# A change to a kernel

A Trainium2 kernel in Tile for eight cores. Each change is traced through the code before it is run; then its result is given, and at the end why.

## The inputs

From the reference program:

~~~python
D_MODEL = 1024
BATCH = 1
SEQ = 256
DEPTH = 2
GRID_W = 64
CTX_LEN = 256
N_MIXERS = 2
EPS = 1e-6
NA_HEADS = 16
NA_HEAD_DIM = D_MODEL // NA_HEADS
WIN_H = 8
WIN_W = 16
HG_HEADS = 8
HG_EXPAND = 128
HG_FDIM = HG_HEADS * HG_EXPAND
HG_HEAD_V = D_MODEL // HG_HEADS
CHUNK = 64
D_FF = -(-(8 * D_MODEL) // (3 * 256)) * 256
N_NA_LAYERS = (DEPTH + 1) // 2
N_HG_LAYERS = DEPTH // 2
kernel_name = 'hybrid_na_hgrn2_dit_block'
_drawn_inputs = setup_float32
def setup_float32(seed: int = 0) -> dict:
    key = jax.random.key(0)
    ks = jax.random.split(key, 20)
    f32 = jnp.float32
    def w(k, shape, fan_in):
        return jax.random.normal(k, shape, f32) * fan_in ** -0.5
    def gain(k, shape):
        return 1.0 + 0.02 * jax.random.normal(k, shape, f32)
    return {
        'x': jax.random.normal(ks[0], (BATCH, SEQ, D_MODEL), f32),
        'c': jax.random.normal(ks[1], (BATCH, D_MODEL), f32),
        'ctx': jax.random.normal(ks[2], (BATCH, CTX_LEN, D_MODEL), f32),
        'c_ctx': jax.random.normal(ks[3], (D_MODEL,), f32),
        'ada_w': w(ks[4], (DEPTH, D_MODEL, 6 * D_MODEL), D_MODEL),
        'ada_b': 0.02 * jax.random.normal(ks[5], (DEPTH, 6 * D_MODEL), f32),
        'norm1_g': gain(ks[6], (DEPTH, D_MODEL)),
        'norm2_g': gain(ks[7], (DEPTH, D_MODEL)),
        'na_w_qkv': w(ks[8], (N_NA_LAYERS, D_MODEL, 3 * D_MODEL), D_MODEL),
        'na_w_o': w(ks[9], (N_NA_LAYERS, D_MODEL, D_MODEL), D_MODEL),
        'na_q_gain': gain(ks[10], (N_NA_LAYERS, NA_HEAD_DIM)),
        'na_k_gain': gain(ks[11], (N_NA_LAYERS, NA_HEAD_DIM)),
        'na_rpb': 0.2 * jax.random.normal(ks[12], (N_NA_LAYERS, NA_HEADS, 2 * WIN_H - 1, 2 * WIN_W - 1), f32),
        'hg_w_in': w(ks[13], (N_HG_LAYERS, D_MODEL, 3 * HG_FDIM + 2 * D_MODEL), D_MODEL),
        'hg_lower': 0.5 * jax.random.normal(ks[14], (DEPTH, 2, HG_FDIM), f32),
        'hg_norm_g': gain(ks[15], (N_HG_LAYERS, HG_HEAD_V)),
        'hg_w_o': w(ks[16], (N_HG_LAYERS, D_MODEL, D_MODEL), D_MODEL),
        'ffn_w_in': w(ks[17], (DEPTH, D_MODEL, 2 * D_FF), D_MODEL),
        'ffn_w_out': w(ks[18], (DEPTH, D_FF, D_MODEL), D_FF),
    }
def setup_float32(seed=0):
    import zlib
    import numpy as np
    out = dict(_drawn_inputs(seed))
    spreads = {}
    factors = {'norm1_g': 6.269,
     'norm2_g': 2.964,
     'na_q_gain': 8.0,
     'na_k_gain': 8.0,
     'na_rpb': 7.759,
     'hg_lower': 5.12,
     'hg_norm_g': 7.36}
    for name, (base, spread) in spreads.items():
        noise = np.random.default_rng([zlib.crc32(name.encode()), seed]).standard_normal(out[name].shape)
        drawn = base * np.exp(spread * noise) if base else spread * noise
        out[name] = jnp.asarray(drawn.astype(out[name].dtype))
    for name, factor in factors.items():
        out[name] = (out[name] * factor).astype(out[name].dtype)
    return out
def setup_inputs():
    return {k: jnp.asarray(v).astype(jnp.bfloat16) for k, v in setup_float32(0).items()}
~~~

## The kernel

This version passes the check below. Parts that the changes do not touch are left out, as marked.

~~~python
import numpy as np
import ml_dtypes
from concourse import mybir
import concourse.bass as bass
BF = mybir.dt.bfloat16
F32 = mybir.dt.float32
I32 = mybir.dt.int32
U16 = mybir.dt.uint16
ACT = mybir.ActivationFunctionType
ALU = mybir.AluOpType
AX = mybir.AxisListType.X
G8 = [list(range(8))]
C8 = ("core_a", "core_b", "hbm")
D = 1024
T = 256
FF = 352
FFT = ((0, 128), (128, 128), (256, 96))
EPS = 1e-6
NEG = -30000.0
def input_shard_spec():
    return {
        "c": (None, C8),
# ... lines 23 to 36 left out
    kc = np.arange(64)
# ... lines 38 to 44 left out
        same = (t[:, None] >> (l + 1)) == (t[None] >> (l + 1))
# ... lines 46 to 48 left out
def kernel(tc, ins, outs):
    nc = tc.nc
    V, S, P, PE, SY = nc.vector, nc.scalar, nc.gpsimd, nc.tensor, nc.sync
    def full(h):
        return h[tuple(slice(None) for _ in h.shape)]
    ins = {k: full(h) for k, h in ins.items()}
# ... lines 55 to 59 left out
    with contextlib.ExitStack() as es:
# ... lines 61 to 63 left out
        tiles = {}
        def T1(shape, dt, name):
            if name not in tiles:
                tiles[name] = cp.tile(shape, dt, name=name)
            return tiles[name]
        def psum(shape, tag, bufs, dt=F32):
            return pp.tile(shape, dt, name=tag, tag=tag, bufs=bufs)
        def mm(shape=(128, 512)):
            return psum(list(shape), "mm", 4)
        def ms(shape=(128, 512)):
            return psum(list(shape), "ms", 2)
        def warm(n, cols=512):
            for _ in range(n):
                PE.matmul(wps[:, 0:cols], lhsT=wsrc[:, 0:128], rhs=wsrc[:, 0:cols], start=True, stop=True)
        def table(func):
            S.activation(dact[:], wsrc[:, 0:1], func)
        def W(shape, dt, tag, bufs=2):
            return wk.tile(shape, dt, name=tag, tag=tag, bufs=bufs)
# ... lines 82 to 88 left out
        def wload(dst, src):
            d = SY.dma_start(out=dst, in_=src)
            if len(chain) >= 3:
                tc.add_manual_dep(d.ins, chain[-3].ins.name, mybir.DependencyInfo(mybir.DependencyClass.Sync, mybir.DependencyReason.DATA), reason="pace")
            chain.append(d)
# ... lines 94 to 96 left out
        ada = T1([128, 6144], BF, "ada")
        ada0, ada0b = ada[:, 0:2048], ada[:, 2048:6144]
        ada1 = T1([128, 6144], BF, "ada1")
        hh_all = T1([128, 2 * 8 * 2 * (T + 2)], BF, "hh_all")
        hh = [hh_all[:, 4128 * s:4128 * s + 4128].rearrange("p (k e t) -> p k e t", k=8, e=2) for s in range(2)]
        whg = hh_all[:, 0:5120].rearrange("p (k j n) -> p k j n", k=8, j=5)
# ... lines 103 to 107 left out
        S.dma_start(out=rowa[0:1, :], in_=ins["c"])
        S.dma_start(out=rowa[1:2, :], in_=ins["c_ctx"].rearrange("(o n) -> o n", o=1))
# ... lines 110 to 125 left out
        V.tensor_copy(out=ident_f[:], in_=ident)
        names = iter(range(100))
        def exchange(dst, src, repeat=None, rearrange=None):
            with tc.collective(replica_groups=G8, shared_outs=[dst[:]], sems=1, stream="x%d" % next(names)) as cc:
                (recv,) = cc.sems
                inc = cc.remote_dma_broadcast_einops(dst[:], src[:], remote_sem=recv, repeat=repeat, rearrange=rearrange)
                cc.wait_inc(recv, inc, acquire=[dst[:]])
        warm(9)
        cps = ms()
        PE.matmul(cps[:, 0:2], lhsT=rowa[0:2, :], rhs=cst[0:2, 0:2], start=True, stop=True)
        cf = T1([128, 2], F32, "cf")
        S.activation(cf[:], cps[:, 0:2], ACT.Silu)
        table(ACT.Exp)
        cs = T1([128, 2, 2], BF, "cs")
        V.tensor_copy(out=cs[:, 0], in_=cf[:])
        V.tensor_tensor(out=cs[:, 1], in0=cf[:], in1=cs[:, 0], op=ALU.subtract)
        def mod_products(ada, n):
            mp = ms([128, n, 2, 2])
            for j in range(n):
                PE.matmul(mp[:, j], lhsT=ada[:, 128 * j:128 * j + 128], rhs=cs[:].rearrange("p e v -> p (e v)"), start=True, stop=True)
            return mp
        mp = mod_products(ada0, 16)
        mAs = T1([128, 16, 2], F32, "mAs")
        V.tensor_copy(out=mAs[:], in_=mp[:, :, 1])
# ... lines 150 to 152 left out
        exchange(mAr, mAs[:].rearrange("p m v -> p (m v)"), repeat="R p f -> S p R f")
        xT = [T1([128, 8, T], BF, "xT%d" % s) for s in range(2)]
        ssx = T1([128, 2, 2], F32, "ssx")
        junk = W([128, D], BF, "junk", 1)
        def transpose_x(s, k2):
            xp = mm([128, 2, T])
            for e in range(2):
                k = 2 * k2 + e
                for j in range(2):
                    PE.matmul(xp[:, e, 128 * j:128 * j + 128], lhsT=xin[s][j][:, 128 * k:128 * k + 128], rhs=ident, start=True, stop=True)
            if k2 % 2:
                S.copy(out=xT[s][:, 2 * k2:2 * k2 + 2], in_=xp[:])
            else:
                V.tensor_copy(out=xT[s][:, 2 * k2:2 * k2 + 2], in_=xp[:])
        def token_sum(s, j):
            S.activation(junk[:], xin[s][j], ACT.Square, accum_out=ssx[:, s, j:j + 1])
        token_sum(1, 0)
        for k2 in range(4):
            transpose_x(1, k2)
        vpa = ms()
        PE.matmul(vpa[:, 0:26], lhsT=rowa[0:26, :], rhs=cst[0:26, 0:26], start=True, stop=True)
        cola = T1([128, 26], F32, "cola")
        V.tensor_copy(out=cola[:], in_=vpa[:, 0:26])
        token_sum(1, 1)
        transpose_x(0, 0)
        transpose_x(0, 1)
        mA = T1([128, 16, 2], F32, "mA")
        V.tensor_reduce(out=mA[:].rearrange("p m v -> p (m v)"), in_=mAr[:].rearrange("p r f -> p f r"), axis=AX, op=ALU.add)
        V.tensor_tensor(out=mA[:], in0=mA[:], in1=cola[:, 2:18].unsqueeze(2).to_broadcast([128, 16, 2]), op=ALU.add)
        aA = T1([128, 8, 2], F32, "aA")
        V.scalar_tensor_tensor(aA[:], mA[:, 8:16], 1.0, cola[:, 18:26].unsqueeze(2).to_broadcast([128, 8, 2]), op0=ALU.add, op1=ALU.mult)
        transpose_x(0, 2)
        transpose_x(0, 3)
        wqkv = T1([128, 8, 3, 128], BF, "wqkv")
        for j in (1, 0, 2):
            wload(wqkv[:, :, j], ins["na_w_qkv"][0].rearrange("(k p) n -> p k n", p=128)[:, :, bass.ds(pid * 128 + j * D, 128)])
# ... lines 189 to 209 left out
        def load_ffn(i, win, wout):
            for kh in range(2):
                for j in range(2):
                    wload(win[:, 4 * kh:4 * kh + 4, j],
                          ins["ffn_w_in"][i].rearrange("(k p) n -> p k n", p=128)[:, 4 * kh:4 * kh + 4, bass.ds(pid * FF + j * 8 * FF, FF)])
            wload(wout[:, 0:2], ins["ffn_w_out"][i][0:256, :].rearrange("(t p) n -> p t n", p=128))
            wload(wout[0:96, 2], ins["ffn_w_out"][i][256:352, :])
        win0 = T1([128, 8, 2, FF], BF, "win")
        wout0 = T1([128, 3, D], BF, "wout")
        load_ffn(0, win0, wout0)
        win1 = ada[:, 0:8 * 2 * FF].rearrange("p (k j n) -> p k j n", k=8, j=2)
        wout1 = wqkv[:].rearrange("p k j n -> p (k j n)").rearrange("p (t n) -> p t n", t=3)
        warm(2)
        X = [T1([128, T], F32, "X0"), T1([128, T], F32, "X1")]
        for s in (1, 0):
            P.tensor_copy(out=X[s][:], in_=xT[s][:, bass.ds(pidp, 1), :].rearrange("p o t -> p (o t)"))
        def prep_hi(s):
            V.tensor_copy(out=hh[s][:, :, 0, T], in_=mA[:, 0:8, s])
            V.tensor_tensor(out=hh[s][:, :, 1, T], in0=mA[:, 0:8, s], in1=hh[s][:, :, 0, T], op=ALU.subtract)
            for k in range(8):
                a = aA[:, k, s:s + 1]
                hi = hh[s][:, k, 0, 0:T]
                if k % 4 == 0:
                    V.tensor_scalar(hi, xT[s][:, k], a, None, op0=ALU.mult)
                else:
                    S.mul(out=hi, in_=xT[s][:, k], mul=a)
        def prep_lo(s):
            for k in range(8):
                V.scalar_tensor_tensor(hh[s][:, k, 1, 0:T], xT[s][:, k], aA[:, k, s:s + 1], hh[s][:, k, 0, 0:T], op0=ALU.mult, op1=ALU.subtract)
        def finish(gen):
            while True:
                try:
                    next(gen)
                except StopIteration as e:
                    return e.value
        def weave(a, b):
            live = [a, b, b]
            while live:
                for g in list(live):
                    if g in live:
                        try:
                            next(g)
                        except StopIteration:
                            live = [x for x in live if x is not g]
        def rsqrt_small(x, n, tag):
            return finish(rsqrt_steps(x, n, tag))
        def rsqrt_steps(x, n, tag):
            yi = W([128, n], I32, tag + "i")
            V.tensor_single_scalar(yi[:], x.bitcast(I32), 1, op=ALU.logical_shift_right)
            yield
            V.tensor_scalar(yi[:], yi[:], -1.0, float(0x5F3759DF), op0=ALU.mult, op1=ALU.add)
            yield
            y = yi[:].bitcast(F32)
            for it in range(2):
                t = W([128, n], F32, tag + "t", 3)
                V.scalar_tensor_tensor(t[:], y, -0.5, y, op0=ALU.mult, op1=ALU.mult)
                yield
                V.tensor_tensor(out=t[:], in0=t[:], in1=x, op=ALU.mult)
                yield
                y2 = W([128, n], F32, tag + "y", 4)
                V.scalar_tensor_tensor(y2[:], t[:], 1.5, y, op0=ALU.add, op1=ALU.mult)
                yield
                y = y2[:]
            return y
        def hilo(r, n, tag):
            rh = W([128, 2, n], BF, tag)
            V.tensor_copy(out=rh[:, 0], in_=r)
            V.tensor_tensor(out=rh[:, 1], in0=r, in1=rh[:, 0], op=ALU.subtract)
            return rh
        def rstd_cols(ss, n, m=2, src=None):
            return finish(rstd_steps(ss, n, m, src))
        def rstd_steps(ss, n, m=2, src=None):
            V.tensor_scalar(ss, ss if src is None else src, 1.0 / n, EPS, op0=ALU.mult, op1=ALU.add)
            yield
            r = yield from rsqrt_steps(ss, m, "nw%d" % m)
            return r, hilo(r, m, "rh%d" % m)
        def spread(rh, o=0, sbuf=True):
            rb = ms()
            for j in range(2):
                for e in range(2):
                    PE.matmul(rb[:, 128 * j:128 * j + 128], lhsT=rh[:, e, o + j:o + j + 1].to_broadcast([128, 128]), rhs=ident, start=(e == 0), stop=(e == 1))
            if not sbuf:
                return rb
            rbc = W([128, T], F32, "rbc", 3)
            S.copy(out=rbc[:], in_=rb[:, 0:T])
            return rbc
        PW = 262
        def gather_send(s, a, sh, name):
            return gather_out(gather_prep(s, a, sh), name)
        def gather_prep(s, a, sh):
            payu = W([128, PW], U16, "pay")
            pay = payu[:].bitcast(BF)
            sq = W([128, T], BF, "sq")
            S.activation(sq[:], X[s][:], ACT.Square)
            V.tensor_scalar(pay[:, 0:T], X[s][:], a[:, s:s + 1], None, op0=ALU.mult)
            V.tensor_copy(out=pay[:, T:T + 1], in_=sh)
            V.memset(pay[:, T + 1:T + 2], 0.0)
            return payu, pay, sq
        def gather_out(prep, name):
            payu, pay, sq = prep
            sp = ms()
            for j in range(2):
                PE.matmul(sp[:, j:j + 1], lhsT=sq[:, 128 * j:128 * j + 128], rhs=ones_b[:, 0:1], start=True, stop=True)
            V.tensor_copy(out=pay[:, T + 2:T + 6].bitcast(F32), in_=sp[:, 0:2])
            evu = T1([128, 8, PW], U16, name)
            exchange(evu, payu, repeat="R p f -> S p R f")
            return evu[:].bitcast(BF)
        def gather_stats(ev):
            return finish(gather_steps(ev))
        def gather_steps(ev):
            ss = W([128, 2], F32, "ss")
            V.tensor_reduce(out=ss[:], in_=ev[:, :, T + 2:T + 6].bitcast(F32).rearrange("p r j -> p j r"), axis=AX, op=ALU.add)
            yield
            return (yield from rstd_steps(ss[:], D))
        def proj(ev, w, m=128):
            ps = mm()
            for k in range(8):
                PE.matmul(ps[:m, 0:T + 1], lhsT=w(k), rhs=ev[:, k, 0:T + 1], start=(k == 0), stop=(k == 7))
            return ps
        def proj_v(ev, w):
            ps = mm([128, 3, 128])
            for k in range(8):
                PE.matmul(ps[:, 2], lhsT=ev[:, k, T:T + 1].to_broadcast([128, 128]), rhs=w(k), start=(k == 0), stop=(k == 7))
            for j in range(2):
                for k in range(8):
                    PE.matmul(ps[:, j], lhsT=ev[:, k, 128 * j:128 * j + 128], rhs=w(k), start=(k == 0), stop=(k == 7))
            return ps
        def take_v(ps, rstd, dst):
            bv = W([128, 128], F32, "bv")
            S.copy(out=bv[:], in_=ps[:, 2])
            for j in range(2):
                V.scalar_tensor_tensor(dst[:, j], ps[:, j], rstd[:, j:j + 1], bv[:], op0=ALU.mult, op1=ALU.add)
        def scaled(ps, rbc, m=128, tag="tsc", bufs=3):
            t = W([128, T], F32, tag, bufs)
            V.tensor_tensor(out=t[:m], in0=ps[:m, 0:T], in1=rbc[:m], op=ALU.mult)
            b = W([128, 1], F32, tag + "b", bufs)
            V.tensor_copy(out=b[:m], in_=ps[:m, T:T + 1])
            return t, b
        def mod_send(ada, m, name):
            mp = mod_products(ada, 8 * m)
            snd = T1([128, 8, m, 2], F32, name + "_s")
            V.tensor_copy(out=snd[:], in_=mp[:, :, 1].rearrange("p (m s) v -> p s m v", s=8))
            V.tensor_tensor(out=snd[:], in0=snd[:], in1=mp[:, :, 0].rearrange("p (m s) v -> p s m v", s=8), op=ALU.add)
            rcv = T1([128, 8, m * 2], F32, name + "_r")
            exchange(rcv, snd[:].rearrange("p s m v -> p s (m v)"), rearrange="R p S f -> S p R f")
            return rcv
        def mod_take(rcv, m, name, bias):
            md = T1([128, m, 2], F32, name)
            V.tensor_reduce(out=md[:].rearrange("p m v -> p (m v)"), in_=rcv[:].rearrange("p r f -> p f r"), axis=AX, op=ALU.add)
            V.tensor_tensor(out=md[:], in0=md[:], in1=bias.unsqueeze(2).to_broadcast([128, m, 2]), op=ALU.add)
            return md
        def amul(sc, g, name):
            a = T1([128, 2], F32, name)
            V.tensor_scalar(a[:], sc, 1.0, g, op0=ALU.add, op1=ALU.mult)
            return a
        bias = T1([128, 2, 6, 64], BF, "bias")
        P.tensor_tensor(out=bias[:], in0=braw[:], in1=valid.unsqueeze(1).unsqueeze(1).to_broadcast([128, 2, 6, 64]), op=ALU.mult)
        P.tensor_tensor(out=bias[:], in0=bias[:], in1=negm.unsqueeze(1).unsqueeze(1).to_broadcast([128, 2, 6, 64]), op=ALU.add)
        colb = T1([128, 22], F32, "colb")
        nrm2 = [colb[:, 0:1], colb[:, 1:2]]
        hgn = colb[:, 6:7]
        gq = T1([128, 1], F32, "gq")
        qT = [T1([128, 2, T], BF, "qT%d" % s) for s in range(2)]
        kT = T1([128, 2, 2, T], BF, "kT")
        vv = T1([128, 4, 128], BF, "vv")
        heads2 = cst[:, 128:256:64]
        prep_hi(1)
        prep_lo(1)
        prep_hi(0)
        token_sum(0, 0)
        token_sum(0, 1)
        prep_lo(0)
        rx, rhx = rstd_cols(ssx[:].rearrange("p s j -> p (s j)"), D, 4)
        rstds = [rx[:, 0:2], rx[:, 2:4]]
        def qk_mm(s, which, fill=0):
            ps = mm()
            for k in range(8):
                if fill:
                    warm(1, fill)
                for e in range(2):
                    PE.matmul(ps[:, 0:T + 1], lhsT=wqkv[:, k, which], rhs=hh[s][:, k, e, 0:T + 1], start=(k + e == 0), stop=(k + e == 8))
            return ps
        def qk_sq(s, which, ps, rbc):
            t, b = scaled(ps, rbc, tag="tqk%d" % which, bufs=2)
            sq = W([128, T], BF, "qsq", 4)
            S.activation(sq[:], t[:], ACT.Square, bias=b[:])
            return t, b, sq
        def qk_stats(sqs):
            st = ms([128, 2, 2, 2, 2])
            for s in range(2):
                for which in range(2):
                    for j in range(2):
                        PE.matmul(st[:, s, which, j], lhsT=sqs[s][which][2][:, 128 * j:128 * j + 128], rhs=heads2, start=True, stop=True)
            ss = W([128, 16], F32, "ss16", 1)
            V.tensor_scalar(ss[:], st[:].rearrange("p s w j h -> p (s w j h)"), 1.0 / 64, EPS, op0=ALU.mult, op1=ALU.add)
            return hilo(rsqrt_small(ss[:], 16, "n16"), 16, "rh16")
        def qk_wide(s, rh):
            rw = W([128, 2, 8, 64], BF, "rw8")
            V.tensor_copy(out=rw[:, 0], in_=rh[:, 0, 8 * s:8 * s + 8].unsqueeze(2).to_broadcast([128, 8, 64]))
            S.copy(out=rw[:, 1], in_=rh[:, 1, 8 * s:8 * s + 8].unsqueeze(2).to_broadcast([128, 8, 64]))
            return rw
        def qk_spread(rw):
            rb = ms([128, 2, T])
            for which in (1, 0):
                for j in range(2):
                    c = 4 * which + 2 * j
                    for e in range(2):
                        PE.matmul(rb[:, which, 128 * j:128 * j + 128], lhsT=rw[:, e, c:c + 2].rearrange("p h f -> p (h f)"), rhs=ident, start=(e == 0), stop=(e == 1))
            return rb
        def qk_norm(s, sqs, rb):
            for which in (1, 0):
                t, b, _ = sqs[which]
                V.scalar_tensor_tensor(t[:], t[:], b[:], rb[:, which], op0=ALU.add, op1=ALU.mult)
            S.copy(out=kT[:, 0, s], in_=sqs[1][0][:])
            S.mul(out=qT[s][:, 0], in_=sqs[0][0][:], mul=gq[:])
            V.tensor_tensor(out=kT[:, 1, s], in0=sqs[1][0][:], in1=kT[:, 0, s], op=ALU.subtract)
            V.scalar_tensor_tensor(qT[s][:, 1], sqs[0][0][:], gq[:], qT[s][:, 0], op0=ALU.mult, op1=ALU.subtract)
        k1 = qk_mm(1, 1, 128)
        q1 = qk_mm(1, 0)
        v1 = proj_v(hh[1][:, :, 0], lambda k: wqkv[:, k, 2])
        k0 = qk_mm(0, 1)
        rbc1 = spread(rhx, 2)
        rbc0 = spread(rhx, 0)
        sk1 = qk_sq(1, 1, k1, rbc1)
# ... lines 434 to 439 left out
        sqs = ((sq0, sk0), (sq1, sk1))
        rh = qk_stats(sqs)
        vpb = ms()
        PE.matmul(vpb[:, 0:22], lhsT=rowb[0:22, :], rhs=cst[0:22, 0:22], start=True, stop=True)
        mBr = mod_send(ada0b, 4, "modB")
        warm(5)
        rw0, rw1 = qk_wide(0, rh), qk_wide(1, rh)
        rb0, rb1 = qk_spread(rw0), qk_spread(rw1)
        warm(4)
        V.tensor_copy(out=colb[:], in_=vpb[:, 0:22])
        V.tensor_scalar(gq[:], colb[:, 20:21], colb[:, 21:22], 0.125, op0=ALU.mult, op1=ALU.mult)
        qk_norm(0, sqs[0], rb0)
        qk_norm(1, sqs[1], rb1)
        take_v(v0, rstds[0], vv[:, 0:2])
        for j in (3, 4, 0, 1, 2):
            wload(whg[:, :, j], ins["hg_w_in"][0].rearrange("(k p) n -> p k n", p=128)[:, :, bass.ds(pid * 128 + j * D, 128)])
        oT = psum([128, 2, T], "oT", 1)
# ... lines 457 to 467 left out
        def att_exp(u, sc):
            nk = 512 if u[0] == 0 else 256
            mx = W([128, 1], F32, "mx", 4)
            V.tensor_reduce(out=mx[:], in_=sc[:, 0:nk], axis=AX, op=ALU.max, negate=True)
            pr = W([128, 512], BF, "pr", 3)
            sm = W([128, 1], F32, "sm", 4)
            S.activation(pr[:, 0:nk], sc[:, 0:nk], ACT.Exp, bias=mx[:], accum_out=sm[:])
            return pr, sm
        def att_transpose(u, st):
            pr, sm = st
            nt = 4 if u[0] == 0 else 2
            V.reciprocal(out=sm[:], in_=sm[:])
            dg = W([128, 128], BF, "dgb", 3)
            V.tensor_scalar(dg[:], ident, sm[:], None, op0=ALU.mult)
            pt = ms()
            for n in range(nt):
                PE.matmul(pt[:, 128 * n:128 * n + 128], lhsT=pr[:, 128 * n:128 * n + 128], rhs=dg[:], start=True, stop=True)
            pts = W([128, 512], BF, "pts", 3)
            S.copy(out=pts[:, 0:128 * nt], in_=pt[:, 0:128 * nt])
            return pts
        def att_out(u, pts):
            s, h, i = u
            hs = slice(64 * h, 64 * h + 64)
            kts = (0, 1, 2, 3) if s == 0 else (2, 3)
            for n, kt in enumerate(kts):
                PE.matmul(oT[hs, s, 128 * i:128 * i + 128], lhsT=vv[:, kt, hs], rhs=pts[:, 128 * n:128 * n + 128],
                          start=(n == 0), stop=(n == len(kts) - 1))
        def o_send(s, name):
            ob = W([128, T], BF, "ob")
            V.tensor_copy(out=ob[:], in_=oT[:, s])
            ev = T1([128, 8, T], BF, name)
            exchange(ev, ob, repeat="R p f -> S p R f")
            return ev
        def residual(s, ev, w, g):
            ps = mm()
            for k in range(8):
                PE.matmul(ps[:, 0:T], lhsT=w(k), rhs=ev[:, k], start=(k == 0), stop=(k == 7))
            V.scalar_tensor_tensor(X[s][:], ps[:, 0:T], g, X[s][:], op0=ALU.mult, op1=ALU.add)
# ... lines 506 to 509 left out
        for t in range(n + 2):
# ... lines 511 to 515 left out
                pts[t - 1] = att_transpose(units[t - 1], sts[t - 1])
            if t - 2 >= 0:
                att_out(units[t - 2], pts[t - 2])
                if t - 2 == 4:
                    mCr = mod_send(ada1[:], 6, "modC")
                if t - 2 == 3:
                    evo[0] = o_send(0, "evo0")
        modB = mod_take(mBr, 4, "modB", colb[:, 9:13])
        a2 = amul(modB[:, 2, :], nrm2[0], "a2")
        evo[1] = o_send(1, "evo1")
        table(ACT.Silu)
        residual(0, evo[0], lambda k: wo[:, k], modB[:, 0, 0:1])
        evf0 = gather_send(0, a2, modB[:, 1, 0:1], "f0g")
        warm(3)
        class Ffn:
            def __init__(self, s, ev, win, wout):
                self.s, self.ev, self.win, self.wout = s, ev, win, wout
                self.act = W([128, 3, T], BF, "act")
            def stats(self):
                ss = W([128, 2], F32, "ss")
                c = V.tensor_reduce(out=ss[:], in_=self.ev[:, :, T + 2:T + 6].bitcast(F32).rearrange("p r j -> p j r"), axis=AX, op=ALU.add)
                self.rh = rstd_cols(ss[:], D)[1]
                return c
            def half(self, t, j):
                o, m = FFT[t]
                return proj(self.ev, lambda k: self.win[:, k, j, o:o + m], m)
            def pre_a(self, t, ps):
                m = FFT[t][1]
                ta, ba = scaled(ps, self.rbc, m)
                sa = W([128, T], F32, "sa")
                S.activation(sa[:m], ta[:m], ACT.Silu, bias=ba[:m])
                return sa
            def pre_u(self, t, ps):
                return scaled(ps, self.rbc, FFT[t][1], "tsu", 2)
            def post(self, t, sa, u):
                m = FFT[t][1]
                V.scalar_tensor_tensor(self.act[:m, t], u[0][:m], u[1][:m], sa[:m], op0=ALU.add, op1=ALU.mult)
            def up01(self, pa=None):
                p0 = [pa or self.half(0, 0), self.half(0, 1)]
                p1 = [self.half(1, 0)]
                self.rbc = spread(self.rh)
                p1.append(self.half(1, 1))
                s0 = self.pre_a(0, p0[0]), self.pre_u(0, p0[1])
                s1 = self.pre_a(1, p1[0])
                self.post(0, *s0)
                return s1, self.pre_u(1, p1[1])
            def up2(self, s1, between=None):
                pa = self.half(2, 0)
                if between:
                    between()
                pu = self.half(2, 1)
                sa = self.pre_a(2, pa)
                if s1:
                    self.post(1, *s1)
                self.post(2, sa, self.pre_u(2, pu))
            def down(self):
                snd = W([128, 8, T], BF, "snd")
                pss = [mm([128, 2, T]) for _ in range(4)]
                def part(q, e, t):
                    m = FFT[t][1]
                    o = 128 * (2 * q + e)
                    PE.matmul(pss[q][:, e], lhsT=self.wout[:m, t, o:o + 128], rhs=self.act[:m, t], start=(t == 0), stop=(t == 2))
                for q in range(4):
                    part(q, 0, 0)
                    part(q, 0, 1)
                for q in range(4):
                    part(q, 0, 2)
                    for t in range(3):
                        part(q, 1, t)
                    (V.tensor_copy if q % 2 else S.copy)(out=snd[:, 2 * q:2 * q + 2], in_=pss[q][:])
                exchange(recv[self.s], snd, rearrange="R p S f -> S p R f")
            def down_half(self, j):
                js = slice(128 * j, 128 * j + 128)
                snd = W([128, 8, 128], BF, "sndh")
                for b in range(2):
                    ps = mm([128, 4, 128])
                    for i in range(4):
                        o = 128 * (4 * b + i)
                        for t, (_, m) in enumerate(FFT):
                            PE.matmul(ps[:, i], lhsT=self.wout[:m, t, o:o + 128], rhs=self.act[:m, t, js], start=(t == 0), stop=(t == 2))
                    (V.tensor_copy if b else S.copy)(out=snd[:, 4 * b:4 * b + 4], in_=ps[:])
                rcv = xin4[:, j].rearrange("p (r t) -> p r t", r=8)
                exchange(rcv, snd, rearrange="R p S f -> S p R f")
                return rcv
            def take(self, g):
                residual(self.s, recv[self.s], lambda k: ident, g)
        residual(1, evo[1], lambda k: wo[:, k], modB[:, 0, 1:2])
        prep = gather_prep(1, a2, modB[:, 1, 1:2])
# ... lines 604 to 612 left out
        modC = mod_take(mCr, 6, "modC", colb[:, 13:19])
# ... lines 614 to 618 left out
        s1 = f1.up01()
        f0.take(modB[:, 3, 0:1])
        prep = gather_prep(0, a3, modC[:, 0, 0:1])
# ... lines 622 to 624 left out
        evl = evs[0]
        nlb = T1([128, 2], F32, "nlb")
        dl = T1([128, 2], F32, "dl")
        V.tensor_tensor(out=dl[:], in0=colb[:, 2:4], in1=colb[:, 4:6], op=ALU.subtract)
        S.activation(dl[:], dl[:], ACT.Tanh, scale=0.5)
        V.tensor_scalar(nlb[:], dl[:], 1.0, 0.25, op0=ALU.add, op1=ALU.mult)
        nnlb = T1([128, 2], F32, "nnlb")
        V.tensor_scalar(nnlb[:], nlb[:], -1.0, None, op0=ALU.mult)
        def gates_take(pss, rbc, kk, ff):
            finish(gates_steps(pss, rbc, kk, ff))
        def gates_steps(pss, rbc, kk, ff):
            ts = []
            for d in range(2):
                t = W([128, T], F32, "tgt%d" % d, 1)
                V.tensor_tensor(out=t[:], in0=pss[d][:, 0:T], in1=rbc[:], op=ALU.mult)
                b = W([128, 1], F32, "tgb%d" % d, 2)
                V.tensor_scalar(b[:], pss[d][:, T:T + 1], 0.5, None, op0=ALU.mult)
                S.activation(t[:], t[:], ACT.Tanh, bias=b[:], scale=0.5)
                ts.append(t)
                yield
            for d in range(2):
                t = ts[d]
                V.tensor_scalar(kk[:, d], t[:], nnlb[:, d:d + 1], nlb[:, d:d + 1], op0=ALU.mult, op1=ALU.add)
                yield
                V.tensor_scalar(ff[:, d], kk[:, d], -1.0, 1.0, op0=ALU.mult, op1=ALU.add)
                yield
        kl = T1([128, 2, T], F32, "kl")
        fl = T1([128, 2, T], F32, "fl")
        vl = T1([128, 2, 128], BF, "vl")
        qs = T1([128, T], F32, "qs")
        gs = T1([128, T], F32, "gs")
        rstl, rhl = gather_stats(evl)
        f1.down()
        pss = [proj(evl, lambda k: whg[:, k, 3 + d]) for d in range(2)]
        rbl = spread(rhl)
        f1.take(modB[:, 3, 1:2])
        prep = gather_prep(1, a3, modC[:, 0, 1:2])
        pq = proj(evl, lambda k: whg[:, k, 0])
        evc = gather_out(prep, "g3c")
        gates_take(pss, rbl, kl, fl)
        t, b = scaled(pq, rbl)
        S.activation(qs[:], t[:], ACT.Silu, bias=b[:])
        pv = proj_v(evl, lambda k: whg[:, k, 1])
# ... lines 668 to 676 left out
        S.copy(out=X4[:, 1], in_=kl[:, 1])
        V.tensor_tensor(out=X4[:, 0], in0=qs[:], in1=fl[:, 0], op=ALU.mult)
        V.tensor_tensor(out=X4[:, 3], in0=qs[:], in1=fl[:, 1], op=ALU.mult)
        S.copy(out=X4[:, 2], in_=kl[:, 0])
        qk0 = T1([128, 2, T], BF, "qk0")
        S.copy(out=qk0[:, 0], in_=qs[:])
        V.tensor_tensor(out=qk0[:, 1], in0=kl[:, 0], in1=kl[:, 1], op=ALU.add)
# ... lines 684 to 687 left out
        def level_scores(hb):
            for j in range(2):
                js = slice(128 * j, 128 * j + 128)
                ap_ = mm([128, 4, 128])
                for l in range(4):
                    q_ = qks[4 * hb + l]
                    PE.matmul(ap_[:, l], lhsT=q_[:, 1, js], rhs=q_[:, 0, js], start=True, stop=True)
                V.tensor_tensor(out=am[j][:, 4 * hb:4 * hb + 4], in0=ap_[:], in1=lev[:, 4 * hb:4 * hb + 4], op=ALU.mult)
        def level(l):
# ... lines 697 to 700 left out
            Qv = qk[:].rearrange("p c (n e h) -> p c n e h", e=2, h=h)
            tv = tots[l][:].rearrange("p c (n e) -> p c n e", e=2)
            S.copy(out=Qv[:, :, :, 1], in_=Xv[:, 0:2, :, 1])
            P.tensor_copy(out=Qv[:, 1, :, 0], in_=Xv[:, 2, :, 0])
            P.tensor_copy(out=Qv[:, 0, :, 0], in_=Xv[:, 3, :, 0])
            qks.append(qk)
            if l < 7:
                bc = [tv[:, :, :, e].unsqueeze(3).to_broadcast([128, 2, nb, h]) for e in range(2)]
# ... lines 709 to 721 left out
        kc, fc = kf[:, 0:2], kf[:, 2:4]
        vc = T1([128, 2, 128], BF, "vc")
        def levels(ls):
            for l in ls:
                yield from level(l)
        def context():
            rstc, rhc = yield from gather_steps(evc)
            pss = [proj(evc, lambda k: whg[:, k, 3 + d]) for d in range(2)]
            rbcc = spread(rhc)
            pvc = proj_v(evc, lambda k: whg[:, k, 1])
            yield
            yield from gates_steps(pss, rbcc, kc, fc)
            take_v(pvc, rstc, vc)
            yield
            kds = []
            for d in range(2):
                pr = W([128, T], F32, "prd")
                V.memset(pr[:, T - 1:T] if d == 0 else pr[:, 0:1], 1.0)
                if d == 0:
                    V.tensor_tensor_scan(out=pr[:, T - 2::-1], data0=fc[:, 0, T - 1:0:-1], data1=zer[:, 0:T - 1], initial=1.0, op0=ALU.mult, op1=ALU.add)
                else:
                    V.tensor_tensor_scan(out=pr[:, 1:T], data0=fc[:, 1, 0:T - 1], data1=zer[:, 0:T - 1], initial=1.0, op0=ALU.mult, op1=ALU.add)
                yield
                kd = W([128, T], BF, "kd")
                V.tensor_tensor(out=kd[:], in0=kc[:, d], in1=pr[:], op=ALU.mult)
                kds.append(kd)
                yield
            return kds
        def late_values():
            t, b = scaled(pg, rbl)
            S.activation(gs[:], t[:], ACT.Silu, bias=b[:])
            yield
            take_v(pv, rstl, vl)
            yield
        out_ = []
        def extras():
            yield from late_values()
            out_.append((yield from context()))
        def all_levels():
            yield from levels(range(4))
            level_scores(0)
            yield
            yield from levels(range(4, 8))
            level_scores(1)
            yield
        weave(all_levels(), extras())
        kds = out_[0]
# ... lines 769 to 773 left out
        S.copy(out=ab[:], in_=ap_[:, 0:2])
        ops = psum([128, 2, T], "oT", 1)[:, 0]
        PE.matmul(ops, lhsT=wsrc[:, 0:128], rhs=wsrc[:, 0:T], start=True, stop=False)
# ... lines 777 to 793 left out
            PE.matmul(ops, lhsT=Sst[d][:], rhs=qe[:, d], start=False, stop=(d == 1))
        osq = W([128, T], BF, "osq")
        S.activation(osq[:], ops, ACT.Square)
        V.scalar_tensor_tensor(gs[:], ops, hgn, gs[:], op0=ALU.mult, op1=ALU.mult)
        hp = ms()
        for j in range(2):
            PE.matmul(hp[:, j:j + 1], lhsT=osq[:, 128 * j:128 * j + 128], rhs=ones_b[:, 0:1], start=True, stop=True)
        ss = W([128, 2], F32, "ss")
        warm(5)
        rb = spread(rstd_cols(ss[:], 128, 2, hp[:, 0:2])[1], 0, False)
        oh = W([128, T], BF, "ob")
        V.tensor_tensor(out=oh[:], in0=gs[:], in1=rb[:, 0:T], op=ALU.mult)
        evo1 = T1([128, 8, T], BF, "evo1")
        exchange(evo1, oh, repeat="R p f -> S p R f")
# ... lines 808 to 816 left out
        S.copy(out=xt[:], in_=xtp[:, 0:T])
        fl_ = Ffn(0, evf, win1, wout1)
        warm(8)
        fl_.stats()
        fl_.up2(fl_.up01())
        rcvs = [fl_.down_half(j) for j in range(2)]
        fo = T1([128, 2, 128], BF, "fo")
        fin = evo[0][:].rearrange("p r (j f) -> p (r j f)", j=2).rearrange("p (j r f) -> p j r f", j=2, r=8)
# ... lines 825 to 833 left out
~~~

## The check

Each version is built for the chip and then run in the instruction-level simulator with its race detector on. The run must end, and the outputs must be finite and agree with the reference within bounds. A version can fail by a data race, a semaphore race, a deadlock, NaN or inf, wrong values, a read of memory that it has not written, or a refusal by the build. The simulator fills memory that was never written with NaN and refuses most reads of bytes that still belong to an earlier tile. Tile gives a tile its slot at its first write; tiles of one tag take their slots in the order in which the code first writes them, while other ready work may be reordered; a deadlock over slots is found when the kernel is built.

## Change 1, to the kernel above

~~~diff
--- before.py
+++ after.py
@@ -130,7 +130,7 @@
                 (recv,) = cc.sems
                 inc = cc.remote_dma_broadcast_einops(dst[:], src[:], remote_sem=recv, repeat=repeat, rearrange=rearrange)
                 cc.wait_inc(recv, inc, acquire=[dst[:]])
-        warm(9)
+        warm(7)
         cps = ms()
         PE.matmul(cps[:, 0:2], lhsT=rowa[0:2, :], rhs=cst[0:2, 0:2], start=True, stop=True)
         cf = T1([128, 2], F32, "cf")
@@ -154,35 +154,33 @@
         xT = [T1([128, 8, T], BF, "xT%d" % s) for s in range(2)]
         ssx = T1([128, 2, 2], F32, "ssx")
         junk = W([128, D], BF, "junk", 1)
-        def transpose_x(s, k2):
+        def transpose_x(s, k2, dve):
             xp = mm([128, 2, T])
             for e in range(2):
                 k = 2 * k2 + e
                 for j in range(2):
                     PE.matmul(xp[:, e, 128 * j:128 * j + 128], lhsT=xin[s][j][:, 128 * k:128 * k + 128], rhs=ident, start=True, stop=True)
-            if k2 % 2:
+            if dve:
+                V.tensor_copy(out=xT[s][:, 2 * k2:2 * k2 + 2], in_=xp[:])
+            else:
                 S.copy(out=xT[s][:, 2 * k2:2 * k2 + 2], in_=xp[:])
-            else:
-                V.tensor_copy(out=xT[s][:, 2 * k2:2 * k2 + 2], in_=xp[:])
         def token_sum(s, j):
             S.activation(junk[:], xin[s][j], ACT.Square, accum_out=ssx[:, s, j:j + 1])
-        token_sum(1, 0)
         for k2 in range(4):
-            transpose_x(1, k2)
+            transpose_x(1, k2, k2 % 2 == 0)
         vpa = ms()
         PE.matmul(vpa[:, 0:26], lhsT=rowa[0:26, :], rhs=cst[0:26, 0:26], start=True, stop=True)
         cola = T1([128, 26], F32, "cola")
         V.tensor_copy(out=cola[:], in_=vpa[:, 0:26])
-        token_sum(1, 1)
-        transpose_x(0, 0)
-        transpose_x(0, 1)
+        transpose_x(0, 0, False)
+        transpose_x(0, 1, False)
         mA = T1([128, 16, 2], F32, "mA")
         V.tensor_reduce(out=mA[:].rearrange("p m v -> p (m v)"), in_=mAr[:].rearrange("p r f -> p f r"), axis=AX, op=ALU.add)
         V.tensor_tensor(out=mA[:], in0=mA[:], in1=cola[:, 2:18].unsqueeze(2).to_broadcast([128, 16, 2]), op=ALU.add)
         aA = T1([128, 8, 2], F32, "aA")
         V.scalar_tensor_tensor(aA[:], mA[:, 8:16], 1.0, cola[:, 18:26].unsqueeze(2).to_broadcast([128, 8, 2]), op0=ALU.add, op1=ALU.mult)
-        transpose_x(0, 2)
-        transpose_x(0, 3)
+        transpose_x(0, 2, False)
+        transpose_x(0, 3, False)
         wqkv = T1([128, 8, 3, 128], BF, "wqkv")
         for j in (1, 0, 2):
             wload(wqkv[:, :, j], ins["na_w_qkv"][0].rearrange("(k p) n -> p k n", p=128)[:, :, bass.ds(pid * 128 + j * D, 128)])
@@ -219,7 +217,7 @@
         load_ffn(0, win0, wout0)
         win1 = ada[:, 0:8 * 2 * FF].rearrange("p (k j n) -> p k j n", k=8, j=2)
         wout1 = wqkv[:].rearrange("p k j n -> p (k j n)").rearrange("p (t n) -> p t n", t=3)
-        warm(2)
+        warm(4)
         X = [T1([128, T], F32, "X0"), T1([128, T], F32, "X1")]
         for s in (1, 0):
             P.tensor_copy(out=X[s][:], in_=xT[s][:, bass.ds(pidp, 1), :].rearrange("p o t -> p (o t)"))
@@ -279,8 +277,9 @@
         def rstd_cols(ss, n, m=2, src=None):
             return finish(rstd_steps(ss, n, m, src))
         def rstd_steps(ss, n, m=2, src=None):
-            V.tensor_scalar(ss, ss if src is None else src, 1.0 / n, EPS, op0=ALU.mult, op1=ALU.add)
-            yield
+            if n:
+                V.tensor_scalar(ss, ss if src is None else src, 1.0 / n, EPS, op0=ALU.mult, op1=ALU.add)
+                yield
             r = yield from rsqrt_steps(ss, m, "nw%d" % m)
             return r, hilo(r, m, "rh%d" % m)
         def spread(rh, o=0, sbuf=True):
@@ -310,7 +309,7 @@
             sp = ms()
             for j in range(2):
                 PE.matmul(sp[:, j:j + 1], lhsT=sq[:, 128 * j:128 * j + 128], rhs=ones_b[:, 0:1], start=True, stop=True)
-            V.tensor_copy(out=pay[:, T + 2:T + 6].bitcast(F32), in_=sp[:, 0:2])
+            V.tensor_scalar(pay[:, T + 2:T + 6].bitcast(F32), sp[:, 0:2], 1.0 / D, EPS / 8, op0=ALU.mult, op1=ALU.add)
             evu = T1([128, 8, PW], U16, name)
             exchange(evu, payu, repeat="R p f -> S p R f")
             return evu[:].bitcast(BF)
@@ -320,14 +319,14 @@
             ss = W([128, 2], F32, "ss")
             V.tensor_reduce(out=ss[:], in_=ev[:, :, T + 2:T + 6].bitcast(F32).rearrange("p r j -> p j r"), axis=AX, op=ALU.add)
             yield
-            return (yield from rstd_steps(ss[:], D))
+            return (yield from rstd_steps(ss[:], None))
         def proj(ev, w, m=128):
             ps = mm()
             for k in range(8):
                 PE.matmul(ps[:m, 0:T + 1], lhsT=w(k), rhs=ev[:, k, 0:T + 1], start=(k == 0), stop=(k == 7))
             return ps
-        def proj_v(ev, w):
-            ps = mm([128, 3, 128])
+        def proj_v(ev, w, ps=None):
+            ps = mm([128, 3, 128]) if ps is None else ps
             for k in range(8):
                 PE.matmul(ps[:, 2], lhsT=ev[:, k, T:T + 1].to_broadcast([128, 128]), rhs=w(k), start=(k == 0), stop=(k == 7))
             for j in range(2):
@@ -345,8 +344,7 @@
             b = W([128, 1], F32, tag + "b", bufs)
             V.tensor_copy(out=b[:m], in_=ps[:m, T:T + 1])
             return t, b
-        def mod_send(ada, m, name):
-            mp = mod_products(ada, 8 * m)
+        def mod_send(mp, m, name):
             snd = T1([128, 8, m, 2], F32, name + "_s")
             V.tensor_copy(out=snd[:], in_=mp[:, :, 1].rearrange("p (m s) v -> p s m v", s=8))
             V.tensor_tensor(out=snd[:], in0=snd[:], in1=mp[:, :, 0].rearrange("p (m s) v -> p s m v", s=8), op=ALU.add)
@@ -376,8 +374,9 @@
         prep_hi(1)
         prep_lo(1)
         prep_hi(0)
-        token_sum(0, 0)
-        token_sum(0, 1)
+        for s in (1, 0):
+            for j in range(2):
+                token_sum(s, j)
         prep_lo(0)
         rx, rhx = rstd_cols(ssx[:].rearrange("p s j -> p (s j)"), D, 4)
         rstds = [rx[:, 0:2], rx[:, 2:4]]
@@ -416,17 +415,30 @@
                     for e in range(2):
                         PE.matmul(rb[:, which, 128 * j:128 * j + 128], lhsT=rw[:, e, c:c + 2].rearrange("p h f -> p (h f)"), rhs=ident, start=(e == 0), stop=(e == 1))
             return rb
-        def qk_norm(s, sqs, rb):
-            for which in (1, 0):
-                t, b, _ = sqs[which]
-                V.scalar_tensor_tensor(t[:], t[:], b[:], rb[:, which], op0=ALU.add, op1=ALU.mult)
-            S.copy(out=kT[:, 0, s], in_=sqs[1][0][:])
-            S.mul(out=qT[s][:, 0], in_=sqs[0][0][:], mul=gq[:])
-            V.tensor_tensor(out=kT[:, 1, s], in0=sqs[1][0][:], in1=kT[:, 0, s], op=ALU.subtract)
-            V.scalar_tensor_tensor(qT[s][:, 1], sqs[0][0][:], gq[:], qT[s][:, 0], op0=ALU.mult, op1=ALU.subtract)
+        def qk_norm(sqs, rbs):
+            items = ((0, 1), (1, 1), (0, 0), (1, 0))
+            def scale(s, which):
+                t, b, _ = sqs[s][which]
+                V.scalar_tensor_tensor(t[:], t[:], b[:], rbs[s][:, which], op0=ALU.add, op1=ALU.mult)
+                if which == 0:
+                    S.mul(out=qT[s][:, 0], in_=t[:], mul=gq[:])
+                else:
+                    S.copy(out=kT[:, 0, s], in_=t[:])
+            def low(s, which):
+                t = sqs[s][which][0]
+                if which == 0:
+                    V.scalar_tensor_tensor(qT[s][:, 1], t[:], gq[:], qT[s][:, 0], op0=ALU.mult, op1=ALU.subtract)
+                else:
+                    V.tensor_tensor(out=kT[:, 1, s], in0=t[:], in1=kT[:, 0, s], op=ALU.subtract)
+            for it in items[:3]:
+                scale(*it)
+            for it in items[:3]:
+                low(*it)
+            scale(*items[3])
+            low(*items[3])
         k1 = qk_mm(1, 1, 128)
         q1 = qk_mm(1, 0)
-        v1 = proj_v(hh[1][:, :, 0], lambda k: wqkv[:, k, 2])
+        v1 = proj_v(hh[1][:, :, 0], lambda k: wqkv[:, k, 2], psum([128, 2, T], "oT", 1)[:].rearrange("p s t -> p (s t)")[:, 0:384].rearrange("p (j t) -> p j t", j=3))
         k0 = qk_mm(0, 1)
         rbc1 = spread(rhx, 2)
         rbc0 = spread(rhx, 0)
@@ -441,15 +453,15 @@
         rh = qk_stats(sqs)
         vpb = ms()
         PE.matmul(vpb[:, 0:22], lhsT=rowb[0:22, :], rhs=cst[0:22, 0:22], start=True, stop=True)
-        mBr = mod_send(ada0b, 4, "modB")
-        warm(5)
+        mpB = mod_products(ada0b, 32)
+        warm(4)
         rw0, rw1 = qk_wide(0, rh), qk_wide(1, rh)
         rb0, rb1 = qk_spread(rw0), qk_spread(rw1)
         warm(4)
         V.tensor_copy(out=colb[:], in_=vpb[:, 0:22])
         V.tensor_scalar(gq[:], colb[:, 20:21], colb[:, 21:22], 0.125, op0=ALU.mult, op1=ALU.mult)
-        qk_norm(0, sqs[0], rb0)
-        qk_norm(1, sqs[1], rb1)
+        qk_norm(sqs, (rb0, rb1))
+        mBr = mod_send(mpB, 4, "modB")
         take_v(v0, rstds[0], vv[:, 0:2])
         for j in (3, 4, 0, 1, 2):
             wload(whg[:, :, j], ins["hg_w_in"][0].rearrange("(k p) n -> p k n", p=128)[:, :, bass.ds(pid * 128 + j * D, 128)])
@@ -516,8 +528,6 @@
                 pts[t - 1] = att_transpose(units[t - 1], sts[t - 1])
             if t - 2 >= 0:
                 att_out(units[t - 2], pts[t - 2])
-                if t - 2 == 4:
-                    mCr = mod_send(ada1[:], 6, "modC")
                 if t - 2 == 3:
                     evo[0] = o_send(0, "evo0")
         modB = mod_take(mBr, 4, "modB", colb[:, 9:13])
@@ -525,8 +535,11 @@
         evo[1] = o_send(1, "evo1")
         table(ACT.Silu)
         residual(0, evo[0], lambda k: wo[:, k], modB[:, 0, 0:1])
-        evf0 = gather_send(0, a2, modB[:, 1, 0:1], "f0g")
-        warm(3)
+        prep = gather_prep(0, a2, modB[:, 1, 0:1])
+        mpC = mod_products(ada1[:], 48)
+        evf0 = gather_out(prep, "f0g")
+        mCr = mod_send(mpC, 6, "modC")
+        warm(1)
         class Ffn:
             def __init__(self, s, ev, win, wout):
                 self.s, self.ev, self.win, self.wout = s, ev, win, wout
@@ -534,7 +547,7 @@
             def stats(self):
                 ss = W([128, 2], F32, "ss")
                 c = V.tensor_reduce(out=ss[:], in_=self.ev[:, :, T + 2:T + 6].bitcast(F32).rearrange("p r j -> p j r"), axis=AX, op=ALU.add)
-                self.rh = rstd_cols(ss[:], D)[1]
+                self.rh = rstd_cols(ss[:], None)[1]
                 return c
             def half(self, t, j):
                 o, m = FFT[t]
@@ -559,7 +572,7 @@
                 s1 = self.pre_a(1, p1[0])
                 self.post(0, *s0)
                 return s1, self.pre_u(1, p1[1])
-            def up2(self, s1, between=None):
+            def up2(self, s1, between=None, halves=False):
                 pa = self.half(2, 0)
                 if between:
                     between()
@@ -567,7 +580,17 @@
                 sa = self.pre_a(2, pa)
                 if s1:
                     self.post(1, *s1)
-                self.post(2, sa, self.pre_u(2, pu))
+                if not halves:
+                    self.post(2, sa, self.pre_u(2, pu))
+                    return
+                m = FFT[2][1]
+                tu = W([128, T], F32, "tsu", 2)
+                bu = W([128, 1], F32, "tsub", 2)
+                V.tensor_copy(out=bu[:m], in_=pu[:m, T:T + 1])
+                for j in range(2):
+                    js = slice(128 * j, 128 * j + 128)
+                    V.tensor_tensor(out=tu[:m, js], in0=pu[:m, js], in1=self.rbc[:m, js], op=ALU.mult)
+                    V.scalar_tensor_tensor(self.act[:m, 2, js], tu[:m, js], bu[:m], sa[:m, js], op0=ALU.add, op1=ALU.mult)
             def down(self):
                 snd = W([128, 8, T], BF, "snd")
                 pss = [mm([128, 2, T]) for _ in range(4)]
@@ -632,7 +655,7 @@
         V.tensor_scalar(nnlb[:], nlb[:], -1.0, None, op0=ALU.mult)
         def gates_take(pss, rbc, kk, ff):
             finish(gates_steps(pss, rbc, kk, ff))
-        def gates_steps(pss, rbc, kk, ff):
+        def gates_steps(pss, rbc, kk, ff, E=V):
             ts = []
             for d in range(2):
                 t = W([128, T], F32, "tgt%d" % d, 1)
@@ -644,9 +667,9 @@
                 yield
             for d in range(2):
                 t = ts[d]
-                V.tensor_scalar(kk[:, d], t[:], nnlb[:, d:d + 1], nlb[:, d:d + 1], op0=ALU.mult, op1=ALU.add)
-                yield
-                V.tensor_scalar(ff[:, d], kk[:, d], -1.0, 1.0, op0=ALU.mult, op1=ALU.add)
+                E.tensor_scalar(kk[:, d], t[:], nnlb[:, d:d + 1], nlb[:, d:d + 1], op0=ALU.mult, op1=ALU.add)
+                yield
+                E.tensor_scalar(ff[:, d], kk[:, d], -1.0, 1.0, op0=ALU.mult, op1=ALU.add)
                 yield
         kl = T1([128, 2, T], F32, "kl")
         fl = T1([128, 2, T], F32, "fl")
@@ -657,11 +680,11 @@
         f1.down()
         pss = [proj(evl, lambda k: whg[:, k, 3 + d]) for d in range(2)]
         rbl = spread(rhl)
+        gates_take(pss, rbl, kl, fl)
+        pq = proj(evl, lambda k: whg[:, k, 0])
         f1.take(modB[:, 3, 1:2])
         prep = gather_prep(1, a3, modC[:, 0, 1:2])
-        pq = proj(evl, lambda k: whg[:, k, 0])
         evc = gather_out(prep, "g3c")
-        gates_take(pss, rbl, kl, fl)
         t, b = scaled(pq, rbl)
         S.activation(qs[:], t[:], ACT.Silu, bias=b[:])
         pv = proj_v(evl, lambda k: whg[:, k, 1])
@@ -701,8 +724,7 @@
             Qv = qk[:].rearrange("p c (n e h) -> p c n e h", e=2, h=h)
             tv = tots[l][:].rearrange("p c (n e) -> p c n e", e=2)
             S.copy(out=Qv[:, :, :, 1], in_=Xv[:, 0:2, :, 1])
-            P.tensor_copy(out=Qv[:, 1, :, 0], in_=Xv[:, 2, :, 0])
-            P.tensor_copy(out=Qv[:, 0, :, 0], in_=Xv[:, 3, :, 0])
+            S.copy(out=Qv[:, ::-1, :, 0], in_=Xv[:, 2:4, :, 0])
             qks.append(qk)
             if l < 7:
                 bc = [tv[:, :, :, e].unsqueeze(3).to_broadcast([128, 2, nb, h]) for e in range(2)]
@@ -730,7 +752,7 @@
             rbcc = spread(rhc)
             pvc = proj_v(evc, lambda k: whg[:, k, 1])
             yield
-            yield from gates_steps(pss, rbcc, kc, fc)
+            yield from gates_steps(pss, rbcc, kc, fc, P)
             take_v(pvc, rstc, vc)
             yield
             kds = []
@@ -743,7 +765,7 @@
                     V.tensor_tensor_scan(out=pr[:, 1:T], data0=fc[:, 1, 0:T - 1], data1=zer[:, 0:T - 1], initial=1.0, op0=ALU.mult, op1=ALU.add)
                 yield
                 kd = W([128, T], BF, "kd")
-                V.tensor_tensor(out=kd[:], in0=kc[:, d], in1=pr[:], op=ALU.mult)
+                P.tensor_tensor(out=kd[:], in0=kc[:, d], in1=pr[:], op=ALU.mult)
                 kds.append(kd)
                 yield
             return kds
@@ -755,13 +777,12 @@
             yield
         out_ = []
         def extras():
+            out_.append((yield from context()))
             yield from late_values()
-            out_.append((yield from context()))
         def all_levels():
-            yield from levels(range(4))
+            yield from levels(range(8))
             level_scores(0)
             yield
-            yield from levels(range(4, 8))
             level_scores(1)
             yield
         weave(all_levels(), extras())
@@ -794,13 +815,20 @@
             PE.matmul(ops, lhsT=Sst[d][:], rhs=qe[:, d], start=False, stop=(d == 1))
         osq = W([128, T], BF, "osq")
         S.activation(osq[:], ops, ACT.Square)
-        V.scalar_tensor_tensor(gs[:], ops, hgn, gs[:], op0=ALU.mult, op1=ALU.mult)
         hp = ms()
         for j in range(2):
             PE.matmul(hp[:, j:j + 1], lhsT=osq[:, 128 * j:128 * j + 128], rhs=ones_b[:, 0:1], start=True, stop=True)
         ss = W([128, 2], F32, "ss")
         warm(5)
-        rb = spread(rstd_cols(ss[:], 128, 2, hp[:, 0:2])[1], 0, False)
+        def scale_gate():
+            yield
+            yield
+            V.scalar_tensor_tensor(gs[:], ops, hgn, gs[:], op0=ALU.mult, op1=ALU.mult)
+            yield
+        def readout_rstd():
+            out_.append((yield from rstd_steps(ss[:], 128, 2, hp[:, 0:2])))
+        weave(readout_rstd(), scale_gate())
+        rb = spread(out_[-1][1], 0, False)
         oh = W([128, T], BF, "ob")
         V.tensor_tensor(out=oh[:], in0=gs[:], in1=rb[:, 0:T], op=ALU.mult)
         evo1 = T1([128, 8, T], BF, "evo1")
@@ -818,7 +846,7 @@
         fl_ = Ffn(0, evf, win1, wout1)
         warm(8)
         fl_.stats()
-        fl_.up2(fl_.up01())
+        fl_.up2(fl_.up01(), halves=True)
         rcvs = [fl_.down_half(j) for j in range(2)]
         fo = T1([128, 2, 128], BF, "fo")
         fin = evo[0][:].rearrange("p r (j f) -> p (r j f)", j=2).rearrange("p (j r f) -> p j r f", j=2, r=8)
~~~

### Trace

1. Diff in order:
- `warm` counts 9→7, 2→4, 5→4, 3→1: `wps` only.
- `transpose_x` takes `dve`: `xT`, tag "mm".
- `token_sum` for stream 1 moves after `prep_hi(0)`: `xin`, `junk`, `ssx`.
- `rstd_steps` skips its scale when `n` is None; `gather_out` scales the partial sums; `gather_steps` and `stats` pass None.
- `proj_v` accepts a `ps`; `v1` takes the "oT" bank.
- `mod_send` takes a ready product; modB is sent after `qk_norm`, modC after `f0g`: tag "ms".
- `qk_norm` runs both streams together: `kT`, `qT`.
- `up2` gains `halves`: "tsu", "tsub", `act`.
- Context gates and `kd` move to `P`; local gates move ahead of `pq`.
- `level` uses one reversed `S.copy`; `late_values` follows `context`; all 8 levels precede the scores.
- The readout interleaves `scale_gate` with the rsqrt.

2. Transposes. All five printed call sites pass the third argument. Stream 1 alternates V, S, V, S; stream 0 is all on S. Both engines may read PSUM, and the output is the same BF slice `2 * k2:2 * k2 + 2`. Values are unchanged.

3. Token sums. Are all four `ssx` columns written before `rstd_cols(ssx…, D, 4)`? The loop writes (1,0), (1,1), (0,0), (0,1), and the reader follows `prep_lo(0)`. Could `xin[1]` be overwritten in between? The printed lines write `xT`, `wqkv`, FFN weights, `X`, `hh`, `bias` and small tiles, not `xin`. The printed reuse through `xin4` is in `down_half`, far later. Lines 189 to 209 are left out and nothing is presumed of them.

4. Statistics. Each core sends `sum * (1/1024) + EPS/8`; eight summed give `total/1024 + EPS`, exactly what `1.0 / n, EPS` computed. Is any reader still scaling? `gather_steps` and `Ffn.stats` both pass None, while the `ssx` path keeps D and the readout keeps 128. The output view starts at byte 2·258 = 516, a multiple of 4, and holds two fp32. The generator still yields inside `rsqrt_steps`, so `finish` gets its tuple.

5. `v1` in "oT". The tile is 2·256·4 = 2048 bytes, one bank; the view takes 384 columns as (3,128). The groups run one after another: column block 2 closes before block 0 opens, so `start` clearing bits over the bank, which the Trainium skill's PSUM page describes, does not disturb an open sum. Tag order becomes `v1`, `oT`, `ops` with one slot. `oT` waits for `take_v(v1…)`, which does not depend on `oT`. That call is in the lines left out around 434, because `vv[:, 2:4]` is written nowhere else in print.

6. "ms" slots around modB, two banks. First-write order: `st`, `vpb`, `mpB`, `rb0`, `rb1`. `st` takes slot 0 and `vpb` slot 1. `mpB` (32·4·4 = 512 bytes) gets slot 0 after `qk_stats` reads `st`. `rb0` gets slot 1 after the `colb` copy. `rb1` then needs `mpB` released. Does the release wait for `rb1`? The readers of `mpB` are the two V lines in `mod_send`, written after `qk_norm(sqs, (rb0, rb1))`, and `qk_norm` needs `rb1` at its second `scale`. In strict text order this would be a cycle. Tile may move ready work, though: `V.tensor_copy(out=snd[:]…)` and the add need only `mpB` and the single tile `snd`. Neither reads anything from `qk_norm`, so both can be placed on V before the stuck scale. The earlier order has the same shape, since the `colb` copy is written after `rb1` and frees its bank; the independence of the two readers is what settles it.

7. `qk_norm`. `items[:3]` is (0,1), (1,1), (0,0), with (1,0) last; each is scaled once, then `low` subtracts the high part just written. `kT[:, 0, s]` precedes `kT[:, 1, s]`, and `gq` is computed before the call. All four cases are covered with the same arithmetic.

8. modC. `mpC` is 48·4·4 = 768 bytes in one "ms" bank; `sp` in `gather_out` takes the other. `mod_send` reads `mpC` afterwards and `modC` is taken later still. `win1` aliases `ada`, whose product still precedes in text order; `ada1` has no printed overwrite. The number of exchanges and names is the same on every core.

9. "mm" in the HGRN part, four banks. `pg` and `pv` now stay live through `context`. First writes then are `pss[0]`, `pss[1]`, `pvc`: 2 + 2 fills the tag and `pvc` needs a fifth. Who frees one? The first `gates_steps` lines read `pss[0]` with `rbcc`, which comes from "ms", and nothing there reads `pvc`. They are ready, so a bank frees. `late_values` reads `pg` with `rbl` and `pv` with `rstl`, also independent of later "mm" tiles. `rbc` has three slots, enough for `rbl`, `rbcc` and one earlier.

10. `P` operands. `tgt`, `nnlb`, `nlb`, `pr` and `kd` are SBUF tiles, and `kc`, `fc` are slices of `kf`, read from SBUF elsewhere. No PSUM operand reaches `P`: the PSUM reads in `gates_steps` stay on V. Tile supplies the waits between P and V.

11. Levels. `Qv[:, ::-1, :, 0]` runs c = 1, 0 against `Xv` 2, 3: 1←2 and 0←3, matching the two removed copies. The view has partition plus c, n, h. A negative step already appears in `pr[:, T - 2::-1]`. With all levels first, `level_scores(0)` uses `qks[0..3]`, appended in the same order. How many slots `qk` has is in the lines left out; the score matmuls of early entries do not need later levels.

12. `up2(halves=True)`. "tsu" is [128,T] and "tsub" [128,1], bufs 2, the same as `scaled` makes. j = 0 writes `act[:96, 2, 0:128]`, j = 1 columns 128 to 255; `down_half(j)` reads the same `js`, and `post(1)` precedes.

13. Readout. `weave` holds [a, b, b]: the first round emits the rstd scale and uses both bare yields; the next round issues the `gs` scaling after one rsqrt step. The loop ends only when both generators finish. `kds = out_[0]` is set earlier; `out_[-1][1]` is the hi/lo pair. `oh` reads `gs` after.

14. No fault follows from the printed lines. The riskiest place is `rb1` waiting on `mpB` in the two-bank "ms" tag, closed by the two `mod_send` V lines being free of `qk_norm`; next comes `pvc` in "mm". The forecast is that the version ends with correct values, with residual risk from the left-out aliases and slot counts.

Verdict before the run: it passes the check (chance of passing: 82 in 100).

### Result

The version deadlocked.

~~~text
concourse.bass_interp.DeadlockException: Deadlock detected!
Tile ms_590 (needed by I-591, InstMatmult from kernel.py::416) is waiting for a slot of tag 'ms' (without tag= or offset=, a tile's tag is its name) of pool 'psum' (bufs=2); all of that tag's slots are held by ms_538, ms_581.
If the tiles on a line above must be live at the same time, raise bufs= for their tag or give some of them another tag.
Core 0, ins I-592, InstMatmult from kernel.py::416 deadlocked waiting for instruction I-591, InstMatmult from kernel.py::416 to start in instruction I-592
Core 0, ins I-593, InstMatmult from kernel.py::416 deadlocked waiting for instruction I-592, InstMatmult from kernel.py::416 to start in instruction I-593
Core 0, ins I-597, InstMatmult from kernel.py::416 deadlocked waiting for instruction I-592, InstMatmult from kernels/tile_own_8
~~~

## Trying a fix

The message says that `rb1` (`ms_590`), first written by I-591, gets none of the two "ms" slots. Counting back, the eight matmuls of `rb0` follow `ms_581`; before it stand two `rw8` tiles with two writes each, `warm(4)` and 32 products, so `ms_538` is `mpB`. The last line is cut. `mpB` is released by its two V readers in `mod_send`, which the change wrote after `qk_norm`. There `scale(1, 1)`, the second scale, waits for `rb1`. Step 6 saw this cycle but let the readers pass that scale; the run refutes this. A repair must put both readers ahead of every V line that needs `rb1`. Calling `mod_send` after the `gq` line does so and keeps the early product. For modC, `mpC` and `sp` fill both slots, and both are read before another "ms" write.

~~~diff
--- before.py
+++ after.py
@@ -461,6 +461,6 @@
         V.tensor_copy(out=colb[:], in_=vpb[:, 0:22])
         V.tensor_scalar(gq[:], colb[:, 20:21], colb[:, 21:22], 0.125, op0=ALU.mult, op1=ALU.mult)
+        mBr = mod_send(mpB, 4, "modB")
         qk_norm(sqs, (rb0, rb1))
-        mBr = mod_send(mpB, 4, "modB")
         take_v(v0, rstds[0], vv[:, 0:2])
         for j in (3, 4, 0, 1, 2):
~~~

V now copies `colb`, computes `gq` and reads `mpB` twice before any scale. The `colb` copy frees `vpb` for `rb0`, and the `mpB` readers free the slot for `rb1`; none of these lines needs `rb0` or `rb1`. No tile or byte is added. The risk is a later fault that the deadlock hid: `pg` and `pv` held across `context` in the four "mm" slots, the `qk` slot count, or an alias in the left-out lines. A pass is more likely than not. Chance of passing: 77 in 100.

The patched version passed the check.

The run confirms that reading `mpB` before `qk_norm` ends the deadlock and that the hidden faults feared did not show; the patched version was not run on a chip. The patch cures the fault. It gives up the change's placing of the modB send after `qk_norm`. "A repair must put both readers ahead" is too strong: finishing stream 0's scales before `scale(1, 1)` would free the bank of `rb0`. No other place needs mending.

## Why change 1 failed

The rule that decides: with every bank of a tag held, the next tile's first write waits until one bank has had its last read, so on an engine that issues its instructions in the order written, at least one bank's last read must not stand behind a line that needs the next tile. Here the last read of `mpB` stands behind `qk_norm`, and `scale(0, 0)`, the last read of `rb0`, stands behind `scale(1, 1)`, so neither bank comes free. That V's later reads were not pulled ahead is inferred from the message. Before the change, `mod_send` preceded `qk_spread`, and stream 0 finished before stream 1.

On a chip. The build stops while the instructions are being ordered, so no program exists and nothing reaches a chip.

The trace in hindsight. Step 6 reached the right place and even wrote "In strict text order this would be a cycle", then closed it with "both can be placed on V before the stuck scale". That Tile may reorder ready work was taken as a promise that it would move these two V reads here; the run refutes that.

Its comparison was also wrong: "The earlier order has the same shape, since the `colb` copy is written after `rb1`". The `colb` copy stands before every `qk_norm` line on V, so nothing that needs `rb1` precedes it.

Step 7 listed the order (0,1), (1,1), (0,0) only for its arithmetic, and did not ask when `rb0` is last read. Two banks against three tiles, two of them with last reads behind the wait for the third, was readable from the printed lines.

Step 14 repeated the same closure. Step 9's `pvc` differs: the reads that free a bank precede any V read of `pvc`, and the patched version passed with it unchanged.

To carry over. When a change delays a PSUM tile's last read or interleaves the readers of two tiles of one tag, walk each reading engine in text order with that tag's slot count. If, on an engine that issues its instructions in the order written, the freeing reads of all the held slots stand behind lines that need the next tile, that is a deadlock risk, and Tile's leave to reorder other ready work does not close it. One slot whose reads stand ahead is enough: in the patched version `scale(0, 0)` still stands behind `scale(1, 1)`, and the bank of `mpB` serves `rb1`.
